# A change to a kernel

A Trainium2 kernel in raw Bass. Each change is traced through the code before it is run; then its result is given, and at the end why.

## The inputs

From the reference program:

~~~python
D_MODEL = 1024
BATCH = 1
SEQ = 128
DEPTH = 1
DEC_BATCH = 1
DEC_SEQ = 512
PAST_LEN = 128
GRID_W = 64
SSD_EXPAND = 2
SSD_D_INNER = SSD_EXPAND * D_MODEL
SSD_HEADDIM = 64
SSD_HEADS = SSD_D_INNER // SSD_HEADDIM
SSD_GROUPS = 8
D_STATE = 128
CONV_W = 5
CHUNK = 128
XBC_DIM = SSD_D_INNER + 2 * SSD_GROUPS * D_STATE
N_HEADS = 16
N_KV_HEADS = 4
HEAD_DIM = D_MODEL // N_HEADS
Q_BLOCK = 128
ROPE_THETA = 10000.0
N_KEYS = 128
N_EXPERTS = N_KEYS * N_KEYS
PEER_HEADS = 8
PEER_TOPK = 16
PEER_DQ = 256
TOK_BLOCK = 128
EPS = 1e-6
IN_SIZES = (SSD_D_INNER, XBC_DIM, SSD_HEADS, SSD_HEADS, N_HEADS * HEAD_DIM,
            N_KV_HEADS * HEAD_DIM, N_KV_HEADS * HEAD_DIM, D_MODEL, D_MODEL)
IN_DIM = SSD_D_INNER + XBC_DIM + 2 * SSD_HEADS + N_HEADS * HEAD_DIM + 2 * N_KV_HEADS * HEAD_DIM + 2 * D_MODEL
kernel_name = "hybrid_ssd_gqa_peer_diffusion_step"
~~~

The reference program's inputs, by name, type and shape:

~~~text
x_prompt: float32 [1, 128, 1024]
x_sample: float32 [1, 512, 1024]
cache_k: float32 [1, 1, 128, 4, 64]
cache_v: float32 [1, 1, 128, 4, 64]
state_ssm_fwd: float32 [1, 1, 32, 64, 128]
state_ssm_bwd: float32 [1, 1, 32, 64, 128]
c: float32 [1, 1024]
c_ctx: float32 [1024]
w_ada: float32 [1, 1024, 6144]
b_ada: float32 [1, 6144]
norm1_w: float32 [1, 1024]
norm2_w: float32 [1, 1024]
w_in: float32 [1, 1024, 9792]
conv_w: float32 [1, 5, 4096]
conv_b: float32 [1, 4096]
a_log_f: float32 [1, 32]
a_log_b: float32 [1, 32]
dt_bias_f: float32 [1, 32]
dt_bias_b: float32 [1, 32]
d_skip: float32 [1, 32]
ssd_norm_w: float32 [1, 2048]
w_ssd_out: float32 [1, 2048, 1024]
q_norm_w: float32 [1, 64]
k_norm_w: float32 [1, 64]
w_attn_out: float32 [1, 1024, 1024]
w_o: float32 [1, 1024, 1024]
w_pq: float32 [1, 1024, 2048]
peer_keys: float32 [1, 8, 2, 128, 128]
peer_u: float32 [1, 16384, 1024]
peer_v: float32 [1, 16384, 1024]
final_norm_w: float32 [1024]
~~~

## The kernel

This version passes the check below. Parts that the changes do not touch are left out, as marked.

~~~python
from contextlib import ExitStack
import concourse.bass as bass
from concourse import mybir
F32 = mybir.dt.float32
F32R = mybir.dt.float32r
U32 = mybir.dt.uint32
BF16 = mybir.dt.bfloat16
ALU = mybir.AluOpType
ACT = mybir.ActivationFunctionType
AX = mybir.AxisListType
P = 128
D = 1024
KD = D // P
# ... lines 14 to 23 left out
PH, TOPK, NKEYS = 8, 16, 128
SLOTS = PH * TOPK
NTS = 2
TS = NTS * P
TD = T - TS
# ... lines 29 to 60 left out
class Stream:
    def __init__(self, nc, K):
        self.nc, self.K = nc, K
    def load(self, sp, n, slot):
        K = self.K
# ... lines 66 to 69 left out
    def hi(self, act, n, slot, tensor_through=True):
        K = self.K
# ... lines 72 to 74 left out
        self.nc.scalar.activation(K.whi[slot][:, :], K.raw[slot][:, :], ACT.Copy).then_inc(K.w_hi_done, 1)
    def lo(self, dve, n, slot):
        K = self.K
        dve.wait_ge(K.w_hi_done, n + 1)
        self.nc.vector.tensor_tensor(K.wlo[slot][:, :], K.raw[slot][:, :], K.whi[slot][:, :].bitcast(F32),
                                     ALU.subtract).then_inc(K.w_lo_done, 1)
    def ready(self, pe, n):
        pe.wait_ge(self.K.w_lo_done, n + 1)
def mm3(nc, out, lhs, rhs, first, last):
    (lh, ll), (rh, rl) = lhs, rhs
    nc.tensor.matmul(out, lh, rh, start=first, stop=False)
    nc.tensor.matmul(out, lh, rl, start=False, stop=False)
    return nc.tensor.matmul(out, ll, rh, start=False, stop=last)
def phase_modulate(nc, K, ctx):
    S = Stream(nc, K)
    sem = K.phase_semaphores(ctx)
# ... lines 91 to 153 left out
    def _(act):
# ... lines 155 to 166 left out
        for t in range(NT):
            for h in range(2):
                act.wait_ge(xT_done, 2 * t + h + 1)
                nc.scalar.activation(xT[:, 4 * h:4 * h + 4, t * P:(t + 1) * P], ps_x[t % 3][h][:, :, :], ACT.Copy).then_inc(xT_ev, 1)
        act.wait_ge(ada_used, 2)
        nc.scalar.activation(row[:, :], ps_row[:, :], ACT.Copy).then_inc(row_done, 1)
        act.wait_ge(dtw_in, 16)
        act.wait_ge(xT_done, 2 * NT)
        nc.scalar.activation(dtwh[:, :], dtw[:, :], ACT.Copy).then_inc(dtw_hi, 1)
# ... lines 176 to 184 left out
        for h in range(2):
            nc.scalar.activation(dtT[0:64, h * TH:(h + 1) * TH], ps_dt[h][0:64, 0:TH], ACT.Copy).then_inc(dt_ev, 1)
        K.leave(act)
    @block.vector
    def _(dve):
        K.enter(dve)
        def split(kd):
# ... lines 192 to 194 left out
            nc.vector.tensor_tensor(K.hT[1][:, kd, :], xT[:, kd, :], K.hT[0][:, kd, :].bitcast(F32), ALU.subtract).then_inc(hlo_done, 1)
# ... lines 196 to 217 left out
        nc.vector.tensor_tensor(dtwl[:, :], dtw[:, :], dtwh[:, :].bitcast(F32), ALU.subtract).then_inc(dtw_lo, 1)
# ... lines 219 to 223 left out
    K.x_turned, K.ada_taken, K.steps_split, K.steps_moved, K.lows_done = xT_done, ada_used, dtw_lo, dt_ev, hlo_done
    K.steps_mm, K.masks_made = dt_mm, iota_done
    @block.tensor
    def _(pe):
# ... lines 228 to 261 left out
        for kd in range(KD):
# ... lines 263 to 268 left out
            for t in range(NT):
                tc = slice(t * P, (t + 1) * P)
                mm3(nc, K.bank[t][:, 0:UC], (K.hT[0][:, kd, tc], K.hT[1][:, kd, tc]), (wh[:, kd, :], wl[:, kd, :]), kd == 0, kd == KD - 1)
        pe.drain().then_inc(K.hilo_free, 1)
        K.leave(pe)
def phase_tokens(nc, K, ctx):
    S = Stream(nc, K)
    sem = K.phase_semaphores(ctx)
# ... lines 277 to 392 left out
    def _(act):
        K.enter(act)
        def square(i, t):
# ... lines 396 to 398 left out
            if i == 2:
                nc.scalar.activation(K.vals[:, t, :], ps[t][:, n:2 * UC], ACT.Copy).then_inc(v_done, 1)
# ... lines 401 to 405 left out
        def evacuate(g):
# ... lines 407 to 414 left out
            nc.scalar.activation(out, ps_t[n % 2][:, :, :], ACT.Copy).then_inc(tr_ev, 1)
# ... lines 416 to 423 left out
        for i in range(PAIRS):
# ... lines 425 to 437 left out
            if i == 0:
                act.wait_ge(ada_used, 2)
                nc.scalar.activation(row[:, :], ps_row[:, :], ACT.Copy).then_inc(row_ev, 1)
# ... lines 441 to 454 left out
    def _(dve):
# ... lines 456 to 462 left out
        def normed(i, t):
# ... lines 464 to 496 left out
            for f, (j, op) in enumerate(((0, ALU.subtract), (1, ALU.add))):
                link(nc.vector.tensor_tensor(t1[:, 0:n], a, tab(0, j), ALU.mult))
                link(nc.vector.tensor_tensor(t2[:, 0:n], b, tab(1, 1 - j), ALU.mult))
                last = nc.vector.tensor_tensor(qo[:, :, :, f, :], t1[:, 0:n], t2[:, 0:n], op)
# ... lines 501 to 562 left out
    def _(pe):
# ... lines 564 to 598 left out
        def unit(u):
# ... lines 600 to 602 left out
            for t in range(NT):
# ... lines 604 to 609 left out
                for kd in range(KD):
                    mm = mm3(nc, ps[t][:, s * UC:(s + 1) * UC], (K.hT[0][:, kd, tc], K.hT[1][:, kd, tc]),
# ... lines 612 to 646 left out
def phase_attention(nc, K, ctx):
    S = Stream(nc, K)
    sem = K.phase_semaphores(ctx)
# ... lines 650 to 661 left out
    KW = T
# ... lines 663 to 667 left out
    ps_s = ctx.enter_context(nc.psum_tensor("a_ps", [P, 2, 2 * 512], F32))
# ... lines 669 to 681 left out
    scores, scores0 = ps_s[:, :, 0:KW], ps_s[:, :, KW:KW + P]
# ... lines 683 to 776 left out
    def _(dve):
        K.enter(dve)
        dve.wait_ge(par_in, 32)
        def maxima(j):
            dve.wait_ge(sc_done, 2 * j + 2)
            ins = nc.vector.tensor_reduce(nmax[:, j, :, 0], scores, axis=AX.X, op=ALU.max, negate=True)
# ... lines 783 to 838 left out
        K.last_output = lambda dve: output(len(PARTS) - 1)
        K.last_convolution = last_convolution
        K.leave(dve)
    @block.scalar
    def _(act):
        K.enter(act)
        act.wait_ge(zero, 1)
        def exponentials(j, e):
# ... lines 847 to 849 left out
            ins = nc.scalar.activation(prob[j % 2][:, e, :], scores[:, e, :], ACT.Exp, bias=nb[:, j, e, 0:1], scale=SCALE,
# ... lines 851 to 855 left out
        def evacuate(j, e):
# ... lines 857 to 862 left out
            nc.scalar.activation(PT[i % 2][:, e, 0:4, at:at + P], ps_t[:, :, :], ACT.Copy)
            if first(j):
                nc.scalar.activation(PT0[:, e, :], first_turn, ACT.Copy)
            nc.scalar.activation(PT[i % 2][:, e, 4, at:at + P], last_turn, ACT.Copy).then_inc(ptev, 1)
        def conv_input(m):
# ... lines 868 to 872 left out
            nc.scalar.activation(cin[:, m % 2, PAD:PAD + P], ps_p[:, 0, 0:P], ACT.Copy)
            nc.scalar.activation(cin[:, m % 2, 2 * PAD + P:2 * PAD + TH], ps_p[:, 0, P:TH], ACT.Copy)
            nc.scalar.activation(cin[:, m % 2, 2 * PAD + TH:2 * PAD + T], ps_p[:, 1, 0:TH], ACT.Copy).then_inc(cin_done, 1)
# ... lines 876 to 891 left out
        K.last_silu = lambda act: silu(GROUPS - 1)
        K.leave(act)
    K.last_store, K.xc_out = (lambda sp: store_xc(sp, GROUPS - 1)), xc_out
    K.all_sums, K.outputs_copied = pv_done, oev
def phase_attn_out(nc, K, ctx):
    S = Stream(nc, K)
    sem = K.phase_semaphores(ctx)
# ... lines 899 to 944 left out
    def _(act):
        K.enter(act)
        for q in range(4):
# ... lines 948 to 950 left out
            nc.scalar.activation(oT[0][:, 2 * q:2 * q + 2, :], K.QT[:, 2 * q:2 * q + 2, :], ACT.Copy).then_inc(oh_done, 1)
        S.hi(act, U_AT + 1, 1)
        K.last_silu(act)
        for i in range(N_AT):
# ... lines 955 to 957 left out
            for b in range(4):
                nc.scalar.activation(yb[i % 2][:, b, :], ps[i % 2][b][:, :], ACT.Copy).then_inc(ev_done, 1)
# ... lines 960 to 963 left out
    def _(dve):
        K.enter(dve)
        for q in range(4):
# ... lines 967 to 969 left out
            nc.vector.tensor_tensor(oT[1][:, 2 * q:2 * q + 2, :], K.QT[:, 2 * q:2 * q + 2, :],
                                    oT[0][:, 2 * q:2 * q + 2, :].bitcast(F32), ALU.subtract).then_inc(ol_done, 1)
# ... lines 972 to 976 left out
    K.yb_evicted, K.yb_out = ev_done, out_done
def phase_ssd(nc, K, ctx):
    S = Stream(nc, K)
    sem = K.phase_semaphores(ctx)
# ... lines 981 to 1018 left out
    def per_head(ap, n):
        return ap.unsqueeze(len(ap.shape)).to_broadcast(list(ap.shape) + [n])
# ... lines 1021 to 1157 left out
    def _(pe):
# ... lines 1159 to 1208 left out
        def piece(u, i):
# ... lines 1210 to 1213 left out
            if s == 0:
# ... lines 1215 to 1217 left out
                for k in range(KD):
                    mm = mm3(nc, ps_z[:, :], (K.hT[0][:, k, tc], K.hT[1][:, k, tc]), (wh[:, k, :], wl[:, k, :]),
# ... lines 1220 to 1256 left out
    def _(act):
        K.enter(act)
        nc.scalar.activation(dAh[:, :, :], K.dtA[:, :, :], ACT.Copy).then_inc(dA_hi, 1)
        nc.scalar.activation(gtr[:, :], K.tri_gt[:, :], ACT.Copy).then_inc(masks_r, 1)
        nc.scalar.activation(ltr[:, :], K.tri_lt[:, :], ACT.Copy).then_inc(masks_r, 1)
        act.wait_ge(dA_lo, 1)
        def token_major(a):
# ... lines 1264 to 1268 left out
            nc.scalar.activation(xb[g % 2][:, c, :], ps_tr, ACT.Copy).then_inc(xb_done, 1)
        def chunk_states(a):
# ... lines 1271 to 1278 left out
            nc.scalar.activation(st[:, ORDER[k]], ps_st[:, :, :], ACT.Copy).then_inc(st_done, 1)
        def backward_rT(b):
            g, c = b // NT, b % NT
            for r, part in ((0, dAh[:, :, :].bitcast(F32)), (1, K.dtA)):
                for h in range(HPG):
                    at = 4 * g + HEADS + h
                    ins = nc.scalar.activation(rT[:, 1, r, h, :], K.tri_ge[:, :], ACT.Copy, scale=part[:, c, at:at + 1])
# ... lines 1286 to 1291 left out
        def evacuate(u, i):
            if u % 2 == 0:
# ... lines 1294 to 1300 left out
                nc.scalar.activation(z[:, i, :], ps_z[:, :], ACT.Copy).then_inc(z_copied, 1)
# ... lines 1302 to 1305 left out
            elif i % 2:
# ... lines 1307 to 1310 left out
                nc.scalar.activation(gst[n % 2][:, :, :], ps_g[:, :, 0:TH], ACT.Copy).then_inc(g_copied, 1)
# ... lines 1312 to 1340 left out
    def _(dve):
        K.enter(dve)
        dve.wait_ge(dA_hi, 1)
        nc.vector.tensor_tensor(K.dtA[:, :, :], K.dtA[:, :, :], dAh[:, :, :].bitcast(F32), ALU.subtract).then_inc(dA_lo, 1)
# ... lines 1345 to 1409 left out
def phase_ssd_out(nc, K, ctx):
    S = Stream(nc, K)
    sem = K.phase_semaphores(ctx)
# ... lines 1413 to 1417 left out
    K.merged_hi_last = sb("o_mhl", [P, 2, T], F32R)
# ... lines 1419 to 1424 left out
    K.merged_hi = sb("o_mh", [P, 6, T], F32R)
# ... lines 1426 to 1543 left out
    def _(act):
        K.enter(act)
        def high(k):
            for b in range(2):
                act.wait_ge(tr_done, 2 * k + b + 1)
                nc.scalar.activation(K.yT[0][:, k, columns(b)], tr_bank(k, b)[:, 0:width(b)], ACT.Copy, scale=wc[:, k:k + 1]).then_inc(hi_done, 1)
        def merged_high(c):
            act.wait_ge(added, c + 1)
            nc.scalar.activation(merged_high_of(c), K.merged[:, 2 * c:2 * c + 2, :], ACT.Copy).then_inc(mh, 1)
# ... lines 1553 to 1555 left out
        for t in range(NT):
            nc.scalar.activation(diag[:, t, :], K.ident[:, :], ACT.Copy, scale=ss[:, t:t + 1]).then_inc(diag_done, 1)
# ... lines 1558 to 1560 left out
        for h in range(2):
            nc.scalar.activation(rrow[:, h * TH:(h + 1) * TH], ps[1][2 + h][:, 0:TH], ACT.Copy).then_inc(row_done, 1)
# ... lines 1563 to 1581 left out
    def _(dve):
        K.enter(dve)
        def low(k):
            for b in range(2):
                dve.wait_ge(hi_done, 2 * k + b + 1)
                nc.vector.scalar_tensor_tensor(K.yT[1][:, k, columns(b)], tr_bank(k, b)[:, 0:width(b)], wc[:, k:k + 1],
                                               K.yT[0][:, k, columns(b)].bitcast(F32), ALU.mult, ALU.subtract).then_inc(lo_done, 1)
        def merged_low(c):
            dve.wait_ge(mh, c + 1)
            nc.vector.tensor_tensor(K.merged_lo[:, 2 * c:2 * c + 2, :], K.merged[:, 2 * c:2 * c + 2, :],
                                    merged_high_of(c).bitcast(F32), ALU.subtract).then_inc(ml, 1)
# ... lines 1593 to 1598 left out
        for k in range(NK):
            low(k)
# ... lines 1601 to 1624 left out
    K.all_products, K.merged_split = mm_done, ml
def phase_mix_out(nc, K, ctx):
    S = Stream(nc, K)
    sem = K.phase_semaphores(ctx)
# ... lines 1629 to 1637 left out
    hf = lambda t: hfS[t] if t < NTS else K.h32[:, :, (t - NTS) * P:(t - NTS + 1) * P]
# ... lines 1639 to 1667 left out
    def _(pe):
# ... lines 1669 to 1678 left out
        for n in range(U_O, U_PQ):
# ... lines 1680 to 1682 left out
            def product(t, k):
                tc = slice(t * P, (t + 1) * P)
                return mm3(nc, ps[t][:, s * UC:(s + 1) * UC], (high(k)[:, tc], K.merged_lo[:, k, tc]),
# ... lines 1686 to 1727 left out
        for t in range(NT):
            squares(t)
            root(t)
            if t:
                modulated(t - 1)
            if t == 3:
                S.hi(act, U_PQ + 1, 1)
        modulated(NT - 1)
        K.leave(act)
    @block.vector
    def _(dve):
        K.enter(dve)
        def residual(i, t):
            n = NT * i + t
            dve.wait_ge(mm_done, n + 1)
            cols = slice(i * 512, (i + 1) * 512)
            if n:
                dve.wait_ge(res, n)
            nc.vector.tensor_tensor(tmp, ps[t][:, :], g1[:, group(t), cols], ALU.mult).then_inc(scaled, 1)
            dve.wait_ge(scaled, n + 1)
            nc.vector.tensor_tensor(x[:, t, cols], x[:, t, cols], tmp, ALU.add).then_inc(res, 1)
        def normed(t):
            dve.wait_ge(sq_done, t + 1)
            nc.vector.tensor_scalar(ss[:, t:t + 1], ss[:, t:t + 1], 1.0 / D, EPS, ALU.mult, ALU.add).then_inc(ms_done, 1)
            dve.wait_ge(rt_done, t + 1)
            nc.vector.reciprocal(ss[:, t:t + 1], ss[:, t:t + 1]).then_inc(r_done, 1)
            dve.wait_ge(r_done, t + 1)
            if t >= 2:
                dve.wait_ge(tr_done, 2 * (t - 1))
            nc.vector.tensor_scalar(xn[t % 2], x[:, t, :], ss[:, t:t + 1], None, ALU.mult).then_inc(xn_done, 1)
        def split(t):
            dve.wait_ge(hf_done, KD * (t + 1))
            part = K.h2S if t < NTS else K.h2D
            tc = slice(t * P, (t + 1) * P) if t < NTS else slice((t - NTS) * P, (t - NTS + 1) * P)
            nc.vector.tensor_copy(part[0][:, :, tc], hf(t)).then_inc(hh, 1)
            dve.wait_ge(hh, t + 1)
            nc.vector.tensor_tensor(part[1][:, :, tc], hf(t), part[0][:, :, tc].bitcast(F32), ALU.subtract).then_inc(hl, 1)
        dve.wait_ge(x_in, 48)
        for t in range(NT):
            residual(0, t)
        S.lo(dve, U_O + 2, 0)
        S.lo(dve, U_O + 3, 1)
        residual(1, 0)
        for t in range(NT + 1):
            if t < NT:
                normed(t)
            if t + 1 < NT:
                residual(1, t + 1)
            if t == 0:
                S.lo(dve, U_PQ, 0)
            if t == 4:
                S.lo(dve, U_PQ + 1, 1)
            if t:
                split(t - 1)
        K.leave(dve)
def phase_route(nc, K, ctx):
    S = Stream(nc, K)
    sem = K.phase_semaphores(ctx)
    sb = lambda n, s, d=F32: ctx.enter_context(nc.sbuf_tensor(n, s, d))
    LOW = -3.0e38
    keys = sb("r_keys", [P, 2 * PH, NKEYS])
    q = [sb(f"r_q{i}", [P, 2, T]) for i in range(2)]
    sc = [sb(f"r_sc{i}", [P, NT, 2, NKEYS]) for i in range(2)]
    v16 = sb("r_v16", [P, NT, 2, TOPK]); i16 = sb("r_i16", [P, NT, 2, TOPK], U32); f16 = sb("r_f16", [P, NT, 2, TOPK], BF16)
    NC = 64
    cand = sb("r_cand", [P, NT, NC])
    bv = sb("r_bv", [P, NT, TOPK])
    ki = sb("r_ki", [P, 3, NT, TOPK], U32); kf = sb("r_kf", [P, 3, NT * TOPK])
    ka = sb("r_ka", [P, 3, NT * TOPK]); kp = sb("r_kp", [P, 2, NT * TOPK]); kc = sb("r_kc", [P, 2, NT, TOPK], BF16)
    name = sb("r_name", [P, 2, TOPK]); names = sb("r_names", [P, 2, TOPK, TOPK], BF16)
    eq = sb("r_eq", [P, 2, NT, TOPK, TOPK], BF16)
    fr = sb("r_fr", [P, 2, NT, TOPK, TOPK], BF16); f_done = sem("r_f_done"); fr_done = sem("r_fr_done"); bs = sb("r_bs", [P, NT, TOPK]); be = sb("r_be", [P, NT, TOPK])
    sm = sb("r_sm", [P, NT])
    slots = sb("r_slots", [P, 3, NT, SLOTS])
    PART = (slice(0, TS), slice(TS, T))
    BLOCKS = [(0, 1, 3, 8), (24, 4, 4, 4), (40, 8, 8, 1), (48, 0, 1, 16)]
    ps_S = ctx.enter_context(nc.psum_tensor("r_psS", [P, 2, TS], F32))
    ps_D = [ctx.enter_context(nc.psum_tensor(f"r_psD{m}", [P, TD], F32)) for m in range(2)]
    ps = [ps_S[:, 0, :], ps_D[0][:, :], ps_S[:, 1, :], ps_D[1][:, :]]
    ps_k = [ctx.enter_context(nc.psum_tensor(f"r_pk{i}", [P, 2, 2, NKEYS], F32)) for i in range(3)]
# ... lines 1808 to 1815 stand in the diff
    k_in = sem("r_k_in"); mm_done = sem("r_mm"); q_done = sem("r_q_done"); sc_mm = sem("r_sc_mm"); sc_done = sem("r_sc_done")
    x_eq = sem("r_x_eq"); x_mul = sem("r_x_mul"); x_sum = sem("r_x_sum"); x_done = sem("r_x_done")
    LOOKED_UP = PH - 1; named = sem("r_named")
    chain = sem("r_chain"); top_done = sem("r_top"); sub_done = sem("r_sub"); be_done = sem("r_be_done"); slot_done = sem("r_slot")
    tr_done = sem("r_tr"); ev_done = sem("r_ev")
    def load_early(queue, i):
        queue.dma_start(ur[i % 2][:, :, :].rearrange("p k c -> p (k c)"), K.u_early[i // 2, i % 2]).then_inc(u_in[i % 2], 16)
    block = K.block
    @block.sync
    def _(sp):
        K.enter(sp)
        sp.dma_start(keys[:, :, :], K.keys_t).then_inc(k_in, 16)
        for i in range(2):
            load_early(sp, i)
        for n in range(U_PQ + 3, U_PQ + 3 + PH):
            S.load(sp, n, n % 2)
        K.leave(sp)
# ... lines 1833 to 1839 stand in the diff
            nc.gpsimd.tensor_tensor(found, found, fr[:, :, :, :, :].rearrange("p c t e k -> p (c t) (e k)"), ALU.mult).then_inc(x_mul, 1)
            pool.wait_ge(x_mul, h + 1)
            for i, n in enumerate((8 * TOPK, 4 * TOPK, 2 * TOPK)):
                nc.gpsimd.tensor_tensor(found[:, :, 0:n], found[:, :, 0:n], found[:, :, n:2 * n], ALU.add).then_inc(x_sum, 1)
                pool.wait_ge(x_sum, 3 * h + i + 1)
            pair = found.rearrange("p (c t) n -> p c t n", c=2)
# ... lines 1846 to 1851 stand in the diff
    def _(pe):
        K.enter(pe)
        def queries(h, s):
            S.ready(pe, h + U_PQ)
            if not (isinstance(h, int) and h == 0):
                pe.wait_ge(q_done, 4 * h)
            wh, wl = (w[s][:, :].rearrange("p (k c) -> p k c", k=KD) for w in (K.whi, K.wlo))
            for m in range(2):
                for k in range(KD):
                    cols = slice(m * P, (m + 1) * P)
                    for lhs, r, first, last in ((wh, 0, k == 0, False), (wh, 1, False, False), (wl, 0, False, k == KD - 1)):
                        for h, part in enumerate((K.h2S, K.h2D)):
                            mm = nc.tensor.matmul(ps[2 * m + h], lhs[:, k, cols], part[r][:, k, :], start=first, stop=last)
            mm.then_inc(mm_done, 1)
        def scores(h, s):
            pe.wait_ge(q_done, 4 * h + 4)
            if not (isinstance(h, int) and h == 0):
                pe.wait_ge(sc_done, 3 * h)
            for t in range(NT):
                for c in range(2):
                    mm = nc.tensor.matmul(ps_k[t // 2][:, t % 2, c, :], q[s][:, c, t * P:(t + 1) * P],
                                          keys[:, bass.ds(2 * h + c, 1), :].rearrange("p o k -> p (o k)"), start=True, stop=True)
# ... lines 1874 to 1893 stand in the diff
        pe.wait_ge(slot_done, PH)
        pe.wait_ge(u_ev, HALVES)
        for t in range(NTD):
            if t:
                pe.wait_ge(ev_done, t)
            for r in range(3):
                mm = nc.tensor.transpose(ps_t[:, r, :], slots[:, r, NTS + t, :], K.ident[:, :])
            mm.then_inc(tr_done, 1)
        K.leave(pe)
    @block.scalar
    def _(act):
        K.enter(act)
        def copies(h, s):
            act.wait_ge(mm_done, h + 1)
            act.sem_inc(K.hilo_free, 1)
            if not (isinstance(h, int) and h < 2):
                act.wait_ge(sc_mm, h - 1)
            for m in range(2):
                for a in range(2):
                    nc.scalar.activation(q[s][:, m, PART[a]], ps[2 * m + a], ACT.Copy).then_inc(q_done, 1)
        def score_copies(h, s):
            act.wait_ge(sc_mm, h + 1)
            if not (isinstance(h, int) and h < 2):
                act.wait_ge(top_done, h - 1)
            for b in range(3):
                n = 2 if b < 2 else 1
                nc.scalar.activation(sc[s][:, 2 * b:2 * b + n, :, :], ps_k[b][:, 0:n, :, :], ACT.Copy).then_inc(sc_done, 1)
        def replicas(h):
            act.wait_ge(f_done, h + 1)
            if h:
                act.wait_ge(x_mul, h)
            for c in range(2):
                nc.scalar.activation(fr[:, c, :, :, :], f16[:, :, c, :].unsqueeze(3).to_broadcast([P, NT, TOPK, TOPK]), ACT.Copy).then_inc(fr_done, 1)
# ... lines 1927 to 1956 stand in the diff
        for t in range(NTD):
            act.wait_ge(tr_done, t + 1)
            nc.scalar.activation(K.slotsT[:, :, t * P:(t + 1) * P], ps_t[:, :, :], ACT.Copy).then_inc(ev_done, 1)
        K.leave(act)
    @block.vector
    def _(dve):
        K.enter(dve)
        done = [0]
        def stage(instructions):
            for ins in instructions:
                done[0] += 1
                ins.then_inc(chain, 1)
            dve.wait_ge(chain, done[0])
        def top16(rows):
            stage(nc.vector.max(best[:, 0:8], values) for values, best, _ in rows)
            stage(nc.vector.max_index(index[:, 0:8], best[:, 0:8], values) for values, best, index in rows)
            stage(nc.vector.match_replace(out=values, in_to_replace=best[:, 0:8], in_values=values, imm_value=LOW)
                  for values, best, _ in rows)
            stage(nc.vector.max(best[:, 8:16], values) for values, best, _ in rows)
            stage(nc.vector.max_index(index[:, 8:16], best[:, 8:16], values) for values, best, index in rows)
        def search(h, s):
            dve.wait_ge(sc_done, 3 * h + 3)
            top16([(sc[s][:, t, c, :], v16[:, t, c, :], i16[:, t, c, :]) for t in range(NT) for c in range(2)])
            for at, a0, na, nb in BLOCKS:
                ins = nc.vector.tensor_tensor(cand[:, :, at:at + na * nb].rearrange("p t (a b) -> p t a b", a=na),
                                              v16[:, :, 0, a0:a0 + na].unsqueeze(3).to_broadcast([P, NT, na, nb]),
                                              v16[:, :, 1, 0:nb].unsqueeze(2).to_broadcast([P, NT, na, nb]), ALU.add)
            ins.then_inc(top_done, 1)
            if h:
                weights(h - 1)
                dve.wait_ge(fr_done, 2 * h)
            nc.vector.tensor_copy(f16[:, :, :, :], i16[:, :, :, :]).then_inc(f_done, 1)
            S.lo(dve, h + U_PQ + 2, h % 2)
            dve.wait_ge(top_done, h + 1)
            top16([(cand[:, t], bv[:, t, :], ki[:, 2, t, :]) for t in range(NT)])
            nc.vector.tensor_tensor(bs[:, :, :], bv[:, :, :], bv[:, :, 0:1].to_broadcast([P, NT, TOPK]), ALU.subtract).then_inc(sub_done, 1)
            stage([nc.vector.tensor_scalar(ki[:, 0], ki[:, 2], 3, None, ALU.logical_shift_right),
                   nc.vector.tensor_scalar(ki[:, 1], ki[:, 2], 2, None, ALU.logical_shift_right)])
            stage([nc.vector.tensor_copy(kf[:, :, :], ki[:, :, :, :].rearrange("p c t k -> p c (t k)"))])
            stage([nc.vector.tensor_scalar(ka[:, 0], kf[:, 0], 3.0, None, ALU.min),
                   nc.vector.tensor_scalar(ka[:, 1], kf[:, 1], 10.0, 6.0, ALU.min, ALU.max),
                   nc.vector.tensor_scalar(ka[:, 2], kf[:, 2], 48.0, 40.0, ALU.min, ALU.max)])
            stage([nc.vector.tensor_tensor(kp[:, 0], ka[:, 1], ka[:, 2], ALU.add),
                   nc.vector.scalar_tensor_tensor(kp[:, 1], ka[:, 1], 4.0, ka[:, 2], ALU.mult, ALU.add)])
            kcf = kc[:, :, :, :].rearrange("p c t k -> p c (t k)")
            stage([nc.vector.tensor_tensor(kcf[:, 0], kp[:, 0], ka[:, 0], ALU.add),
                   nc.vector.scalar_tensor_tensor(kp[:, 1], ka[:, 0], 8.0, kp[:, 1], ALU.mult, ALU.add)])
            stage([nc.vector.tensor_tensor(kcf[:, 1], kp[:, 1], kf[:, 2], ALU.subtract)])
            if h == 0:
                dve.wait_ge(named, 1)
            if h:
                dve.wait_ge(x_done, h)
            for c in range(2):
                nc.vector.tensor_tensor(eq[:, c, :, :, :], kc[:, c, :, :].unsqueeze(2).to_broadcast([P, NT, TOPK, TOPK]),
                                        names[:, c, :, :].unsqueeze(1).to_broadcast([P, NT, TOPK, TOPK]), ALU.is_equal).then_inc(x_eq, 1)
        def look_up(h):
            slot = slice(TOPK * h, TOPK * (h + 1))
            dve.wait_ge(x_eq, 2 * h + 2)
            dve.wait_ge(fr_done, 2 * h + 2)
            found = eq[:, :, :, :, :].rearrange("p c t e k -> p (c t) (e k)")
            stage([nc.vector.tensor_tensor(found, found, fr[:, :, :, :, :].rearrange("p c t e k -> p (c t) (e k)"), ALU.mult)])
            for n in (8 * TOPK, 4 * TOPK, 2 * TOPK):
                stage([nc.vector.tensor_tensor(found[:, :, 0:n], found[:, :, 0:n], found[:, :, n:2 * n], ALU.add)])
            pair = found.rearrange("p (c t) n -> p c t n", c=2)
            stage([nc.vector.tensor_tensor(slots[:, 0:2, :, slot], pair[:, :, :, 0:TOPK], pair[:, :, :, TOPK:2 * TOPK], ALU.add)])
        def weights(h):
            slot = slice(TOPK * h, TOPK * (h + 1))
            dve.wait_ge(be_done, h + 1)
            stage([nc.vector.tensor_reduce(sm[:, :], be[:, :, :], axis=AX.X, op=ALU.add)])
            stage([nc.vector.reciprocal(sm[:, :], sm[:, :])])
            nc.vector.tensor_tensor(slots[:, 2, :, slot], be[:, :, :], sm[:, :].unsqueeze(2).to_broadcast([P, NT, TOPK]),
                                    ALU.mult).then_inc(slot_done, 1)
            dve.wait_ge(slot_done, h + 1)
        stage([nc.vector.tensor_copy(name[:, 0, 0:1], K.iota[:, 61:62]),
               nc.vector.tensor_copy(name[:, 0, 1:TOPK], K.iota[:, 46:61]),
               nc.vector.tensor_scalar(name[:, 1, :], K.iota[:, 0:TOPK], -1.0, 64.0, ALU.mult, ALU.add)])
        nc.vector.tensor_copy(names[:, :, :, :], name[:, :, :].unsqueeze(3).to_broadcast([P, 2, TOPK, TOPK])).then_inc(named, 1)
        for h in range(PH):
            search(h, h % 2)
        look_up(PH - 1)
        weights(PH - 1)
# ... lines 2038 to 2041 left out
def phase_gates(nc, K, ctx):
    sem = K.phase_semaphores(ctx)
# ... lines 2044 to 2047 left out
    hots = [sb("e_hot", [P, Q, P])] + [v.rearrange("p (q c) -> p q c", q=Q) for v in
            [K.ysum[:, i, :] for i in range(2)] + [K.h32[:, :, :].rearrange("p k t -> p (k t)")[:, i * D:(i + 1) * D] for i in range(3)]]
# ... lines 2050 to 2058 left out
    K.ae_in = sem("p_ae_in"); K.ve_in = [sem("p_ve_in0"), sem("p_ve_in1")]
    K.gate_products, K.gates_copied, K.rows_copied, K.last_gates = mm_done, ev_done, row_done, stage[(BLOCKS - 1) % 2]
# ... lines 2061 to 2124 left out
    def _(act):
        K.enter(act)
        nc.scalar.activation(identr[:, :], K.ident[:, :], ACT.Copy).then_inc(id_done, 1)
        for g in range(ALL):
            if g < NTS:
                act.wait_ge(row_mm, g + 1)
                for i in range(2):
                    nc.scalar.activation(K.hrow[:, g, i * 512:(i + 1) * 512].rearrange("p (k c) -> p k c", k=4), ps_h[i][:, :, :], ACT.Copy).then_inc(row_done, 1)
# ... lines 2133 to 2135 left out
            for h in range(2):
                act.wait_ge(mm_done, 2 * g + h + 1)
                at = Q * i + Q // 2 * h
                nc.scalar.activation(stage[b % 2][:, :, at:at + Q // 2].rearrange("p i t -> p t i"),
                                     ps[g % 2][h][:, :, :], ACT.Copy).then_inc(ev_done, 1)
        K.leave(act)
def phase_experts(nc, K, ctx):
    sem = K.phase_semaphores(ctx)
# ... lines 2144 to 2150 left out
    FIRST = [sum(COUNT[:r]) for r in range(R)]
# ... lines 2152 to 2272 left out
    def _(pe):
        K.enter(pe)
        def hidden(r):
# ... lines 2276 to 2278 left out
            for m in range(2):
                if r:
                    pe.wait_ge(a_done, 2 * r + (m - 1))
                for k in range(KD):
                    cols = slice(m * P, (m + 1) * P)
                    nc.tensor.matmul(ps_a[m][:, :], wh[:, k, cols], K.h2D[0][:, k, :], start=k == 0, stop=False)
                    nc.tensor.matmul(ps_a[m][:, :], wh[:, k, cols], K.h2D[1][:, k, :], start=False, stop=False)
                    mm = nc.tensor.matmul(ps_a[m][:, :], wl[:, k, cols], K.h2D[0][:, k, :], start=False, stop=k == KD - 1)
# ... lines 2287 to 2323 left out
    def _(act):
        K.enter(act)
        def split_hi(unit):
            slot = slot_of(unit)
            act.wait_ge(K.w_loaded[slot], (unit - slot + 2) * 8)
            nc.scalar.activation(K.whi[slot][:, :], K.raw[slot][:, :], ACT.Copy).then_inc(K.w_hi_done, 1)
# ... lines 2330 to 2335 left out
        def w_hi(r):
# ... lines 2337 to 2339 left out
            nc.scalar.activation(Wh[r % 2][:, :, :], A[:, :, :], ACT.Copy).then_inc(wh_done, 1)
# ... lines 2341 to 2372 left out
    def _(dve):
# ... lines 2374 to 2377 left out
        def split_lo(unit):
            slot = slot_of(unit)
            dve.wait_ge(K.w_hi_done, unit + 1)
            nc.vector.tensor_tensor(K.wlo[slot][:, :], K.raw[slot][:, :], K.whi[slot][:, :].bitcast(F32),
                                    ALU.subtract).then_inc(K.w_lo_done, 1)
# ... lines 2383 to 2394 left out
        def w_lo(r):
# ... lines 2396 to 2398 left out
            nc.vector.tensor_tensor(Wl[r % 2][:, :, :], A[:, :, :], Wh[r % 2][:, :, :].bitcast(F32), ALU.subtract).then_inc(wl_done, 1)
# ... lines 2400 to 2491 left out
def run_phase(nc, K, phase, begins=True, ends=True):
    if begins:
        K.new_ctx, K.new_sems, K.phases_left = ExitStack(), [], K.phases_run
# ... lines 2495 to 2497 left out
        def sem(name):
            sems.append(sem_ctx.enter_context(nc.semaphore(name)))
            return sems[-1]
# ... lines 2501 to 2511 left out
    K.phase_semaphores, K.clear_previous, K.enter, K.leave = phase_semaphores, clear_previous, enter, leave
# ... lines 2513 to 2516 left out
        K.previous_ctx, K.previous_sems = K.new_ctx, K.new_sems
def build(nc, K):
    ctx = ExitStack()
    with ctx:
        sb = lambda n, s, d=F32: ctx.enter_context(nc.sbuf_tensor(n, s, d))
        sem = lambda n: ctx.enter_context(nc.semaphore(n))
        K.raw = [sb(f"w_raw{i}", [P, 8 * UC]) for i in range(2)]
        K.whi = [sb(f"w_hi{i}", [P, 8 * UC], F32R) for i in range(2)]
        K.wlo = [sb(f"w_lo{i}", [P, 8 * UC], F32R) for i in range(2)]
        K.w_loaded = [sem("w_loaded0"), sem("w_loaded1")]
        K.previous_ctx, K.previous_sems = ExitStack(), []
        K.left, K.phases_run = sem("phases_left"), 0
        K.block = ctx.enter_context(nc.Block())
        K.w_hi_done, K.w_lo_done, K.hilo_free = (sem(n) for n in ("w_hi_done", "w_lo_done", "hilo_free"))
        K.ident, K.ones, K.iota = sb("ident", [P, P]), sb("ones", [P, P]), sb("iota", [P, P])
        K.tri_le, K.tri_gt, K.tri_ge, K.tri_lt = (sb(n, [P, P]) for n in ("tri_le", "tri_gt", "tri_ge", "tri_lt"))
        K.mul1, K.add1, K.mul2, K.add2 = (sb(n, [P, KD, 2]) for n in ("mul1", "add1", "mul2", "add2"))
        K.silu_c = sb("silu_c", [P, KD, 2])
        K.ssq = sb("ssd_ssq", [P, NT, GROUPS])
        K.dt, K.dtA = sb("dt", [P, NT, 64]), sb("dtA", [P, NT, 64])
        K.decay = sb("decay", [P, 6, NT * HEADS])
# ... lines 2538 to 2553 left out
        K.so_free = sem("so_free")
        with ExitStack() as m:
            K.merged = m.enter_context(nc.sbuf_tensor("merged", [P, KD, T], F32))
        K.merged_lo = sb("merged_lo", [P, KD, T], F32R)
# ... lines 2558 to 2560 left out
        K.h2D = [sb(f"h2D{i}", [P, KD, TD], F32R) for i in range(2)]
        flat = K.merged[:, :, :].rearrange("p k t -> p (k t)")
        K.hrow, K.ysum = (flat[:, i * NTS * D:(i + 1) * NTS * D].rearrange("p (t d) -> p t d", t=NTS) for i in range(2))
        K.sidx, K.sgate = (flat[:, 4 * D + i * NTS * SLOTS:4 * D + (i + 1) * NTS * SLOTS].bitcast(d).rearrange("p (t s) -> p t s", t=NTS)
                           for i, d in enumerate((U32, F32)))
        K.g_out = [sem("g_out0"), sem("g_out1")]
        K.gathered = [sem(f"gathered{b}") for b in range(RING)]
        with ExitStack() as s:
            v_at = nc.sbuf_base
            K.h2S = [s.enter_context(nc.sbuf_tensor(f"h2S{i}", [P, KD, TS], F32R)) for i in range(2)]
            K.h32 = s.enter_context(nc.sbuf_tensor("h32", [P, KD, TD], F32))
# ... lines 2572 to 2577 left out
        run_phase(nc, K, phase_experts, begins=False)
# ... lines 2579 to 2582 left out
def kernel(**inputs):
# ... lines 2584 to 2598 left out
    u_early = u[list(EARLY)].reshape(len(EARLY), P, 8, 2, P).transpose(0, 3, 1, 2, 4).reshape(len(EARLY), 2, P, D)
    v_early = v[list(EARLY)]
# ... lines 2601 to 2629 left out
    K = Shared()
# ... lines 2631 to 2638 left out
        setattr(K, name, nc.dram_tensor(name, shape, F32, kind="Internal").ap())
# ... lines 2640 to 2645 left out
~~~

## The check

Each version is built for the chip and then run in the instruction-level simulator with its race detector on. The run must end, and the outputs must be finite and agree with the reference within bounds. A version can fail by a data race, a semaphore race, a deadlock, NaN or inf, wrong values, a read of memory that it has not written, or a refusal by the build. The simulator fills memory that was never written with NaN and refuses most reads of bytes that still belong to an earlier tile. The race detector takes semaphore waits and drains, with what follows from them, as order. Queue order serves between TensorE's matmuls and transposes, except in the row-tile case below; on another engine it does not order a compute instruction's write after an earlier compute instruction's read, whatever the distance. It also counts as data races, when nothing orders them, two engines on one PSUM bank and 32-partition quadrant, reads included; two matmuls from different row tiles of one tiling mode into one bank and quadrant; and two Pool instructions in which different Q7 cores both read or both write the same 16 partitions, the cores being counted from each operand's start partition. A wait on an engine's compute instruction covers its earlier compute instructions. Most reads of SBUF or PSUM bytes last written under another tensor's name are refused, padding included.

## Change 1, to the kernel above

~~~diff
--- before.py
+++ after.py
@@ -1808,8 +1808,13 @@
     ps_u = [ctx.enter_context(nc.psum_tensor(f"r_pu{m}", [P, TD], F32)) for m in range(2)]
     ps_t = ps_u[1][:, :].rearrange("p (r c) -> p r c", r=3)
     HALVES = 2 * len(EARLY)
-    beside = lambda h: range(h - 1, h) if h else range(0)
-    LATE = range(PH - 1, HALVES)
+    HELD = (1, 1, 1, 2, 1, 2, 2, 2)
+    behind_queries = lambda h: range(sum(HELD[:h]), sum(HELD[:h]) + 1)
+    behind_scores = lambda h: range(sum(HELD[:h]) + 1, sum(HELD[:h + 1]))
+    LATE = range(sum(HELD), HALVES)
+    low = K.merged_lo[:, :, :].rearrange("p k t -> p (k t)")
+    uh, ul = ([low[:, (2 * r + m) * KD * P:(2 * r + m + 1) * KD * P].rearrange("p (k c) -> p k c", k=KD) for m in range(2)] for r in range(2))
+    uh_done = sem("r_uh_done"); ul_done = sem("r_ul_done")
     ur = [sb(f"r_ur{m}", [P, KD, P]) for m in range(2)]
     ua = [sb(f"r_ua{m}", [P, TD]) for m in range(2)]
     u_in = [sem("r_u_in0"), sem("r_u_in1")]; u_mm = sem("r_u_mm"); u_ev = sem("r_u_ev"); a_out = [sem("r_a_out0"), sem("r_a_out1")]
@@ -1833,7 +1838,17 @@
     @block.gpsimd
     def _(pool):
         K.enter(pool)
+        def early_lo(i):
+            m = i % 2
+            pool.wait_ge(uh_done, i + 1)
+            if i >= 2:
+                pool.wait_ge(u_mm, i - 1)
+            nc.gpsimd.tensor_tensor(ul[m], ur[m][:, :, :], uh[m].bitcast(F32), ALU.subtract).then_inc(ul_done, 1)
+        for i in behind_queries(0):
+            early_lo(i)
         for h in range(LOOKED_UP):
+            for i in list(behind_scores(h)) + list(behind_queries(h + 1)):
+                early_lo(i)
             pool.wait_ge(x_eq, 2 * h + 2)
             pool.wait_ge(fr_done, 2 * h + 2)
             found = eq[:, :, :, :, :].rearrange("p c t e k -> p (c t) (e k)")
@@ -1846,6 +1861,8 @@
             nc.gpsimd.tensor_tensor(slots[:, 0:2, :, TOPK * h:TOPK * (h + 1)], pair[:, :, :, 0:TOPK], pair[:, :, :, TOPK:2 * TOPK],
                                     ALU.add).then_inc(x_done, 1)
             pool.wait_ge(x_done, h + 1)
+        for i in list(behind_scores(PH - 1)) + list(LATE):
+            early_lo(i)
         K.clear_previous(pool)
         K.leave(pool)
     @block.tensor
@@ -1874,20 +1891,21 @@
             mm.then_inc(sc_mm, 1)
         def early_hidden(i):
             m = i % 2
-            pe.wait_ge(u_in[m], 16 * (i // 2 + 1))
+            pe.wait_ge(ul_done, i + 1)
             if i >= 2:
                 pe.wait_ge(u_ev, i - 1)
             for k in range(KD):
-                mm = nc.tensor.matmul(ps_u[m][:, :], ur[m][:, k, :], K.h32[:, k, :], start=k == 0, stop=k == KD - 1)
+                mm = mm3(nc, ps_u[m][:, :], (uh[m][:, k, :], ul[m][:, k, :]), (K.h2D[0][:, k, :], K.h2D[1][:, k, :]), k == 0, k == KD - 1)
             mm.then_inc(u_mm, 1)
-        queries(0, 0)
-        pe.wait_ge(k_in, 16)
-        scores(0, 0)
-        for h in range(1, PH):
+        for h in range(PH):
             queries(h, h % 2)
-            for i in beside(h):
+            for i in behind_queries(h):
                 early_hidden(i)
+            if h == 0:
+                pe.wait_ge(k_in, 16)
             scores(h, h % 2)
+            for i in behind_scores(h):
+                early_hidden(i)
         for i in LATE:
             early_hidden(i)
         pe.wait_ge(x_done, LOOKED_UP)
@@ -1927,30 +1945,45 @@
         def gate_exp(h):
             act.wait_ge(sub_done, h + 1)
             nc.scalar.activation(be[:, :, :], bs[:, :, :], ACT.Exp).then_inc(be_done, 1)
+        def early_hi(i):
+            m = i % 2
+            act.wait_ge(u_in[m], 16 * (i // 2 + 1))
+            if i >= 2:
+                act.wait_ge(u_mm, i - 1)
+            nc.scalar.activation(uh[m], ur[m][:, :, :], ACT.Copy).then_inc(uh_done, 1)
         def early_gelu(i):
             m = i % 2
             act.wait_ge(u_mm, i + 1)
             if i + 2 < HALVES:
+                act.wait_ge(ul_done, i + 1)
                 load_early(act, i + 2)
             if i >= 2:
                 act.wait_ge(a_out[m], 16 * (i // 2))
             nc.scalar.activation(ua[m][:, :], ps_u[m][:, :], ACT.Gelu_apprx_tanh).then_inc(u_ev, 1)
             act.wait_ge(u_ev, i + 1)
             act.dma_start(K.a_dram[i // 2, m], ua[m][:, :]).then_inc(a_out[m], 16)
+        early_hi(0)
+        early_hi(1)
         for h in range(PH):
             copies(h, h % 2)
-            for i in beside(h):
+            for i in behind_queries(h):
                 early_gelu(i)
             score_copies(h, h % 2)
             S.hi(act, h + (U_PQ + 2), h % 2)
+            for i in behind_scores(h):
+                early_gelu(i)
+            for i in range(sum(HELD[:h]), sum(HELD[:h + 1])):
+                early_hi(i + 2)
             if h:
                 replicas(h - 1)
                 gate_exp(h - 1)
         for i in LATE:
             early_gelu(i)
-            if i - LATE[0] == 2:
+            if i + 2 < HALVES:
+                early_hi(i + 2)
+            if i - LATE[0] == 0:
                 replicas(PH - 1)
-            if i - LATE[0] == 3:
+            if i - LATE[0] == 1:
                 gate_exp(PH - 1)
         for m in range(2):
             act.wait_ge(a_out[m], 16 * len(EARLY))
~~~

### Trace

1. The diff, in order.
 - Constants: `beside` goes. `HELD`, `behind_queries`, `behind_scores` and a new `LATE` come. `uh` and `ul` are views of `K.merged_lo`, with new semaphores `uh_done` and `ul_done`.
 - Pool: `early_lo(i)` reads `ur[m]` and `uh[m]`, writes `ul[m]`, and increments `ul_done`. It is placed before the loop, at the top of each trip, and after the loop.
 - PE: `early_hidden` waits on `ul_done` instead of `u_in`, and uses `mm3` on `uh`, `ul` and `K.h2D`. The order per h becomes queries, `behind_queries`, scores, `behind_scores`.
 - ACT: `early_hi(i)` writes `uh[m]`. `early_gelu` gains a `ul_done` wait before the reload. The loop body gains a `behind_scores` loop and an `early_hi` loop before `replicas`, and the offsets inside `LATE` become 0 and 1.

2. Index ranges. The prefix sums of `HELD = (1,1,1,2,1,2,2,2)` are 0,1,2,3,5,6,8,10,12.
 - `behind_queries(h)` is 0,1,2,3,5,6,8,10 for h = 0..7.
 - `behind_scores(h)` is empty for h = 0,1,2,4, and is 4,7,9,11 for h = 3,5,6,7.
 - `LATE` starts at 12. Together these cover every i once, in ascending order, on PE, Pool and ACT.
 - `gate_exp(PH-1)` needs `HALVES` of at least 14. `EARLY` stands in lines left out, so this cannot be settled.

3. Shapes and space. The five-tile `NT` follows from the `ps_k` copies (2+2+1), so T = 640. `K.merged_lo` then holds 8*640 = 5120 elements per partition. `uh` takes 0..2047 and `ul` takes 2048..4095, which fits. Each view rearranges to [P, 8, 128]. The output `ps_u[m]` is 384 fp32 = 1536 bytes, within one bank. The stationary and moving operands are both F32R. The Pool instruction touches only SBUF, which is legal for that engine.

4. Who used `K.merged_lo` before? The products of phase_mix_out read it. Can ACT's `early_hi(0)` overwrite it while those matmuls run? DVE's `residual(1, 4)` waits on `mm_done` 10, which is every product. `normed(4)` follows it, and ACT's `modulated(NT - 1)` uses what comes from `normed(4)`, though its waits are in lines left out. The Pool write to `ul` follows `uh_done`, so it inherits ACT's order. On the printed lines no race shows here.

5. Reuse of `ur`, `uh` and `ul`, traced for i = 2 (m = 0).
 - The reload of `ur[0]` stands in `early_gelu(0)` behind `act.wait_ge(ul_done, 1)`. Pool has finished `early_lo(0)` by then, and that instruction waited for `uh_done` 1, so both readers are finished.
 - `early_hi(2)` waits on `u_in[0]` at 32 and on `u_mm` at 1, so matmul group 0 has finished with `uh[0]`. Pool's read of `uh[0]` came before `ul_done` 1, which that group awaited.
 - `early_lo(2)` waits on `u_mm` 1 before writing `ul[0]`.
 These orders close through the waits. `ul_done` and `uh_done` each have a single incrementing engine in index order.

6. Later use of those bytes. `K.merged` is released by its `ExitStack` just before `merged_lo` is allocated, so `hrow` and `ysum` probably lie over the same bytes. ACT's `hrow` writes in phase_gates come after `early_gelu` has awaited all of `u_mm`. The transposes into `slotsT` wait on `pe.wait_ge(u_ev, HALVES)`. The writers of `ysum` stand in lines left out.

7. Progress on the first trips. Pool runs `early_lo(0)`, then `early_lo(1)` at the top of h = 0, then the lookup of head 0. That lookup waits on `x_eq` 2 and `fr_done` 2. `fr_done` 2 comes from `replicas(0)` in ACT's trip h = 1. Before it, ACT needs `early_gelu(1)`, hence `u_mm` 2, hence `ul_done` 2, and `early_lo(1)` stood ahead of the lookup. `early_hi(3)` needs its load, issued in `early_gelu(1)`, and `u_mm` 2. That trip moves.

8. Trip h = 2. `behind_scores(2)` is empty. ACT needs `early_gelu(2)`, so `ul_done` 3. Pool does `early_lo(2)` at the top of its h = 1, after the lookup of head 0, which was released in ACT's trip 1. ACT then reaches `replicas(1)` and `fr_done` becomes 4. Pool's lookup of head 1 goes through. At the top of its h = 2, Pool takes `early_lo(3)`, so `ul_done` reaches 4. It then waits for the lookup of head 2: `pool.wait_ge(fr_done, 2 * h + 2)` with h = 2, that is 6.

9. Trip h = 3, the first with a non-empty `behind_scores`. Does ACT reach `replicas(2)`, the only source of `fr_done` 5 and 6?
 - ACT runs `copies(3)`, then `early_gelu(3)`, which needs `u_mm` 4 and `ul_done` 4, both available. Then come `score_copies(3)` and `S.hi`.
 - Next is `for i in behind_scores(h): early_gelu(i)` with i = 4. Its first line is `act.wait_ge(u_mm, i + 1)`, that is 5.
 - `u_mm` 5 comes from PE's `early_hidden(4)`, which begins with `pe.wait_ge(ul_done, i + 1)`, that is 5.
 - `ul_done` 5 comes from Pool's `early_lo(4)`. This stands at the top of Pool's trip h = 3, behind the whole of trip h = 2 with its wait on `fr_done` 6.
 - `fr_done` 6 comes from `replicas(h - 1)` in ACT's trip h = 3, which stands after the `early_gelu(4)` loop.
 The ring closes: ACT waits on PE, PE on Pool, Pool on ACT.

10. Could another increment open the ring? `fr_done` is incremented only in `replicas`, two per call. The calls before ACT's blocked line are `replicas(0)` and `replicas(1)`, total 4. `ul_done` is incremented only in `early_lo`, and calls 0..3 give 4. `u_mm` is incremented only at the end of `early_hidden`, and calls 0..3 give 4. The Trainium skill ("PSUM — Partial Sum Buffer") describes the ScalarE and GpSimdE queues as strict FIFO, so the later `replicas(2)` and `early_lo(4)` cannot pass the blocked waits. Each engine's sequencer runs its own stream in order.

11. DVE offers no way out. In `search(3)` it waits for `fr_done` 6 and for `x_done` 3, both behind the same ring.

12. Weighing. The views, reuse of buffers and operand types hold up on the printed lines. The length of `LATE` and the phase boundaries remain partly unseen. The ring at h = 3 does not depend on timing: it needs `fr_done` 6, `ul_done` 5 and `u_mm` 5, each held behind another. The forecast is that the run stops in the fourth head, with ACT, PE and Pool waiting on each other.

Verdict before the run: it deadlocks (chance of passing: 3 in 100).

### Result

The version deadlocked.

~~~text
DeadlockException: Deadlock detected!
simulate(): machine quiescent with 13 timeline(s) still parked — deadlock:
  Core 0: PL waits for ACT, ACT waits for PE, PE waits for PL.
  Core 0: PL is stuck at I-14586 (TensorTensor, kernel.py:1855): r_fr_done (Sem133) is 4 and must be >= 6. ACT I-16153 (Activation, kernel.py:1944) would add 1, but comes 9 instructions after I-16139, where ACT is stuck; 11 more instructions would add to it.
  Core 0: ACT is stuck at I-16139 (EventSemaphore, just before kernel.py:1827): r_u_mm (Sem128) is 4 and must be >= 5. PE I-15287 (Matmult, kernel.py:87) would add 1, but comes 24 instructions after I-15263, where PE is stuck; 11 more instructions would add to it.
  Core 0: PE is stuck
~~~

## Trying a fix

Step 9 found this ring: r_fr_done 4 of 6 on PL, r_u_mm 4 of 5 on ACT; PE's lines are cut. Pool must run early_lo for behind_scores(h + 1) before lookup h. Its uh_done is already available, so Pool's order is the place to mend.

~~~diff
--- before.py
+++ after.py
@@ -1845,8 +1845,8 @@
                 pool.wait_ge(u_mm, i - 1)
             nc.gpsimd.tensor_tensor(ul[m], ur[m][:, :, :], uh[m].bitcast(F32), ALU.subtract).then_inc(ul_done, 1)
-        for i in behind_queries(0):
+        for i in list(behind_queries(0)) + list(behind_scores(0)):
             early_lo(i)
         for h in range(LOOKED_UP):
-            for i in list(behind_scores(h)) + list(behind_queries(h + 1)):
+            for i in list(behind_queries(h + 1)) + list(behind_scores(h + 1)):
                 early_lo(i)
             pool.wait_ge(x_eq, 2 * h + 2)
@@ -1862,5 +1862,5 @@
                                     ALU.add).then_inc(x_done, 1)
             pool.wait_ge(x_done, h + 1)
-        for i in list(behind_scores(PH - 1)) + list(LATE):
+        for i in LATE:
             early_lo(i)
         K.clear_previous(pool)
~~~

Pool now takes halves 4, 7, 9 and 11 before lookups 2, 4, 5 and 6. With HELD at most 2, each needed early_hi stands in ACT's trip h or earlier, ahead of replicas(h - 1), so no reverse ring forms. Every index still comes once, in order. What remains is HALVES, likely 14, and the unprinted writers of the merged_lo bytes in the next phases, which the deadlock may have hidden. Chance of passing: 85 in 100.

The patched version passed the check.

The run confirms that the simulated program ends without a race and with right outputs; the patched version was not run on a chip. The patch cures the ring and keeps the change, but four lookups now stand behind an extra `early_lo`. The first changed line adds nothing, as `behind_scores(0)` is empty. The cause's "Pool must run" is too strong: ACT's `replicas(h - 1)` and `gate_exp(h - 1)` could move ahead of its `behind_scores` loop. "HALVES, likely 14" was a guess; it is 16.

## Why change 1 failed

The deciding rule comes from the code: one engine's stream waits in order, and the increment that would open the ring lies behind the blocked wait. The Trainium skill's statement that ScalarE and GpSimdE queues are strict FIFO agrees. In the kernel before the change, `early_hidden` waited on `u_in` and `u_ev`, neither of which Pool increments. A chip would hang on the same waits.

The trace in hindsight. The forecast was right, and steps 9 and 10 decided it. Step 11 omits that DVE first meets `weights(2)`, which waits for `be_done` 3 from the equally blocked `gate_exp(2)`; its conclusion stands. The doubt in step 2 is settled: `u_mm` at 4, one increment named and 11 more give 16, so `HALVES` is 16, above the 14 needed. Steps 4 and 6 rested partly on left-out lines. The pass of the patched version, which keeps those buffers, shows no race in them under the checker.

To carry over. When an engine that already waits on a second engine is inserted into a chain that the second engine consumes, trace each trip of every engine in the chain. For each output of the inserted engine, check that no increment it must wait for before that output is issued after the wait that the output must release.
